# A change to a kernel

A Trainium2 kernel in raw Bass. Each change is traced through the code before it is run; then its result is given, and at the end why.

## The inputs

From the reference program:

~~~python
D_MODEL = 1024
BATCH = 1
SEQ = 1024
DEPTH = 1
DEC_BATCH = 8
DEC_SEQ = 16
PAST_LEN = 512
CHUNK = 64
Q_BLOCK = 128
N_HEADS = 8
QK_NOPE = 64
QK_ROPE = 32
V_HEAD = 64
Q_LORA = 256
KV_LORA = 128
ROPE_THETA = 10000.0
MLA_SCALE = (QK_NOPE + QK_ROPE) ** -0.5
CONV_WIDTH = 512
CONV_K = 3
MIX_WIDTH = N_HEADS * V_HEAD + CONV_WIDTH
IN_WIDTH = Q_LORA + KV_LORA + QK_ROPE + 3 * CONV_WIDTH
SPLITS = [Q_LORA, Q_LORA + KV_LORA, Q_LORA + KV_LORA + QK_ROPE,
          Q_LORA + KV_LORA + QK_ROPE + CONV_WIDTH, Q_LORA + KV_LORA + QK_ROPE + 2 * CONV_WIDTH]
N_MEM = 256
X_HEADS = 4
X_HEAD_DIM = D_MODEL // X_HEADS
X_SCALE = X_HEAD_DIM ** -0.5
N_GROUPS = 4
EXPERTS_PER_GROUP = 8
N_EXPERTS = N_GROUPS * EXPERTS_PER_GROUP
TOP_K = 2
D_EXPERT = 512
MOE_BLOCK = 128
ALPHA = (2 * DEPTH) ** 0.25
BETA = (8 * DEPTH) ** -0.25
LN_EPS = 1e-5
RMS_EPS = 1e-6
kernel_name = "hybrid_mla_shortconv_hiermoe_stream_step"
~~~

The reference program's inputs, by name, type and shape:

~~~text
x_prompt: float32 [1, 1024, 1024]
x_sample: float32 [8, 16, 1024]
cache_kv_latent: float32 [1, 8, 512, 128]
cache_k_rope: float32 [1, 8, 512, 32]
cache_conv: float32 [1, 8, 2, 512]
cache_mem_k: float32 [1, 8, 256, 4, 256]
cache_mem_v: float32 [1, 8, 256, 4, 256]
mem_prompt: float32 [1, 256, 1024]
w_in: float32 [1, 1024, 1952]
q_norm_g: float32 [1, 256]
kv_norm_g: float32 [1, 128]
w_uq: float32 [1, 256, 768]
w_ukv: float32 [1, 128, 1024]
conv_w: float32 [1, 3, 512]
w_out: float32 [1, 1024, 1024]
ln1_g: float32 [1, 1024]
ln1_b: float32 [1, 1024]
w_xq: float32 [1, 1024, 1024]
w_xk: float32 [1, 1024, 1024]
w_xv: float32 [1, 1024, 1024]
w_xo: float32 [1, 1024, 1024]
ln2_g: float32 [1, 1024]
ln2_b: float32 [1, 1024]
w_router_group: float32 [1, 1024, 4]
b_router_group: float32 [1, 4]
w_router_expert: float32 [1, 1024, 32]
b_router_expert: float32 [1, 4, 8]
w_exp_gate: float32 [1, 32, 1024, 512]
w_exp_up: float32 [1, 32, 1024, 512]
w_exp_down: float32 [1, 32, 512, 1024]
ln3_g: float32 [1, 1024]
ln3_b: float32 [1, 1024]
~~~

## The kernel

This version passes the check below. Parts that the changes do not touch are left out, as marked.

~~~python
import concourse.bass as bass
from concourse import mybir
from contextlib import ExitStack, contextmanager
def consts_table():
    import numpy as np
    p = np.arange(128)
    ident = np.eye(128, dtype=np.float32)
    tri = (p[:, None] < p[None, :]).astype(np.float32)
    ones = np.ones((128, 128), np.float32)
    half = 16
    inv = (np.float32(10000.0) ** (-np.arange(half, dtype=np.float32) / np.float32(half))).astype(np.float32)
    rope = np.zeros((128, 9, 64), np.float32)
# ... lines 13 to 36 left out
def encoder_layer_kernel(nc, A, O):
# ... lines 38 to 40 left out
    P, D, NT, PT = 128, 1024, 9, 8
    NB, ROWS, PAST = 8, 16, 512
    H, DN, DR, DV = 8, 64, 32, 64
    HW = DN + DR
    QL, KL, CW = 256, 128, 512
    INW = QL + KL + DR + 3 * CW
    XH, XD, MEM = 4, 256, 256
    NG, EG, NE, FE = 4, 8, 32, 512
    KT = D // P
# ... lines 50 to 80 left out
    u_dram = nc.dram_tensor("u_rows_prompt", [PT * P + 2, CW], f32).ap()
    us_dram = nc.dram_tensor("u_rows_sample", [NB, ROWS + 2, CW], f32).ap()
    gb_dram = nc.dram_tensor("gate_rows", [NT * P, CW], f32).ap()
# ... lines 84 to 88 left out
    with ctx:
        def sb(name, shape, dt=f32):
            return ctx.enter_context(nc.sbuf_tensor(name, shape, dt))[tuple(slice(None) for _ in shape)]
# ... lines 92 to 98 left out
        with nc.sbuf_tensor("x_high0", [P, D], f32r) as first:
            x_high = [first[:, :]]
        conv_w = sb("conv_w_rows", [P, 3, CW])
# ... lines 102 to 107 left out
        zero_row = sb("zero_row", [2, CW])
        with nc.sbuf_tensor("x_high1", [P, D], f32r) as second:
            x_high.append(second[:, :])
        shift2 = sb("shift2", [P, D])
# ... lines 112 to 126 left out
        ARENA, ROUNDED = 47872, 30720
# ... lines 128 to 133 left out
        with nc.sbuf_tensor("below_lows", [P, LOWS[0]], f32), nc.sbuf_tensor("x_low0", [P, D], f32r) as first, \
                nc.sbuf_tensor("between_lows", [P, LOWS[1] - LOWS[0] - D], f32), nc.sbuf_tensor("x_low1", [P, D], f32r) as second:
            x_low += [first[:, :], second[:, :]]
        rounded = sb("rounded", [P, ROUNDED], f32r)
        beside = sb("beside", [P, ARENA - ROUNDED])
        mixTs = beside[:, 46336 - ROUNDED:46336 - ROUNDED + 4 * P].rearrange("p (k c) -> p k c", k=4)
        def area(at, *dims):
            n = 1
            for d in dims:
                n *= d
            assert at + n <= ARENA, (at, dims)
            got, names = arena[:, at:at + n], "abc"[:len(dims)]
            if len(dims) == 1:
                return got
            return got.rearrange(f"p ({' '.join(names)}) -> p {' '.join(names)}",
                                 **{c: d for c, d in zip(names, dims)})
        def pair(at, *dims):
            n = 1
            for d in dims:
                n *= d
            return [area(at + u * n, *dims) for u in (0, 1)]
        WA, KEEP = 0, 3 * KT * D
        w_ukv = area(KEEP, H, DN + DV)
        latT = area(KEEP + 1024, NT * P)
        krTs = area(KEEP + 2176, P)
        memkT = area(KEEP + 2304, KT, MEM)
        memv = area(KEEP + 4352, 2, D)
        ATT = KEEP + 6400
        attn = area(ATT, PT, H * DV)
        VAL = ATT + 4096
        value = area(VAL, PT, H * DV)
        WORK = VAL + 4096
        mem, memT, memk = area(VAL, 2, D), area(VAL + 2048, 2, KT, P), area(ATT + 2 * D, 2, D)
        w_xk, w_xv = area(WA, KT, D), area(WA + 8192, KT, D)
        def high(c):
            return rounded[:, c * 2 * D:c * 2 * D + D]
        def low(c):
            return rounded[:, c * 2 * D + D:(c + 1) * 2 * D]
        w_lat = [area(WA + 16384 + k * (INW - 2 * CW), INW - 2 * CW) for k in range(KT)]
        w_stage = [beside[:, WORK - ROUNDED + o * D:WORK - ROUNDED + (o + 1) * D] for o in (0, 1, 2, 4, 5, 6, 0, 1)]
        assert (LOWS[0], LOWS[1]) == (WORK + 3 * D, WORK + 7552)
        x_a, xT_a = pair(ATT, D), pair(ATT + 2 * D, KT, P)
        w_uq, sq_junk = area(VAL, 2, H * HW), area(VAL + 1536, QL)
        rot_q = [(area(o, H, DR), area(o + H * DR, H, DR)) for o in (VAL + 1792, WORK + 7040)]
        rot_k = [(area(o, 1, DR), area(o + DR, 1, DR)) for o in (VAL + 3776, VAL + 3840)]
        cqn, ckvn, krpad, cqT = pair(VAL + 2304, QL), pair(VAL + 2816, KL), pair(VAL + 3072, HW), pair(VAL + 3264, 2, P)
        kT = pair(WORK, D)
        gbs, us = pair(WORK + 2048, CW), pair(WORK + 4096, CW)
        qrow = pair(WORK + 5120, H * HW)
        q_gain, kv_gain = area(WA + 23808, QL), area(WA + 23808 + QL, KL)
        qh, wk = pair(WA + 16384, PT, HW), pair(WA + 17920, DN)
        qT, pr, prT = pair(WORK + 2048, D), pair(WORK + 4096, D), pair(WORK + 6144, PT, P)
        kr_all = area(WA + 16384, DN + NB * 4 * DR)
        lat_all, lat_new = area(WA + 18048, NB, 4 * KL), area(WA + 22144, NB, KL)
# ... lines 188 to 205 stand in the diff
        qxT_p, probs, probsT = area(40192, KT, 2 * P), pair(42240, D), area(44288, KT, 2 * P)
        q_sample, qxT_s = area(40192, D), conv_w[:, 0:2, :].rearrange("p a c -> p (a c)").rearrange("p (k c) -> p k c", k=KT)
        xr2, res2 = pair(KEEP, D), pair(26624, D)
        qx_b, px_b, pxT_b = area(28928, KT, 32), area(29184, MEM), area(29440, 2, P)
        x2T, po_b = area(29696, KT, P), area(28928 - 256, MEM)
        mk_b, mv_b, mkT_b = area(40192, 2, D), area(42240, 2, D), area(44288, KT, MEM)
        CH = 12
        w_raw = [beside[:, o:o + 4 * D].rearrange("p (k n) -> p k n", k=4) for o in (0, 8448, 12544)]
        def halves(at, n):
            return [[rounded[:, at + (2 * u + s) * n:at + (2 * u + s + 1) * n] for s in (0, 1)] for u in (0, 1)]
        xT_parts, hidT_parts = halves(CH * 2 * D, D), halves(CH * 2 * D + 4 * D, FE)
        xg, yo = ([beside[:, at + u * D:at + (u + 1) * D] for u in (0, 1)] for at in (4 * D, 6 * D))
        hid = [conv_w[:, u, :] for u in (0, 1)]
        MORE = 2 * NT
        at = [36864]
        def route(*dims):
# ... lines 222 to 224 left out
            got, names = beside[:, at[0] - ROUNDED:at[0] - ROUNDED + size], "abc"[:len(dims)]
            at[0] += size
# ... lines 227 to 233 left out
        assert at[0] <= 39168
        at[0] = 47360
# ... lines 236 to 238 left out
        assert at[0] <= ARENA
        r_cmp, r_cmp2 = r_prod.rearrange("p k t e -> p (k t e)")[:, 0:NE * NT].rearrange("p (e t) -> p e t", t=NT), \
            r_prod.rearrange("p k t e -> p (k t) e")
        sel_slot = rounded[:, 26624:26624 + 2 * PT * P].rearrange("p (k t c) -> p k t c", k=2, t=PT)
        sel_blk = rounded[:, 28672:28672 + 2 * NT * NE].rearrange("p (k t e) -> p k t e", k=2, t=NT)
        sel_last = rounded[:, 29248:29248 + 2 * P].rearrange("p (k t c) -> p k t c", k=2, t=1)
        more_slot, more_blk = rounded[:, 26624:26624 + MORE * P].rearrange("p (n c) -> p n c", n=MORE), \
            rounded[:, 29248:29248 + 2 * MORE].rearrange("p (n c) -> p n c", c=2)
        xl = [area(WA + t * D, D) for t in range(NT)]
        gain3, shift3 = area(WA + 9 * D, D), area(WA + 10 * D, D)
        yk = [area(WA + (11 + 2 * t) * D, 2, D) for t in range(NT)]
# ... lines 250 to 253 left out
        T = [ctx.enter_context(nc.psum_tensor(f"T{u}", [P, 1024], f32)) for u in (0, 1)]
# ... lines 255 to 261 left out
        x_in = [sem(f"x_in{u}") for u in (0, 1)]
# ... lines 263 to 265 left out
        w_high, w_low, xT_low = (sem(n) for n in ("w_high", "w_low", "xT_low"))
# ... lines 267 to 281 left out
        ln_in, conv_ready = sem("ln_in"), sem("conv_ready")
        conv_in = [sem(f"conv_in{u}") for u in (0, 1)]
        ring_in = [sem(f"ring_in{r}") for r in range(4)]
        w_used = sem("w_used")
        rowsT_ps, rows_high, rows_low, o_low, product_ps = (sem(n) for n in ("rowsT_ps", "rows_high", "rows_low", "o_low", "product_ps"))
# ... lines 287 to 316 left out
        GB, GC, GV = QL + KL + DR, QL + KL + DR + CW, QL + KL + DR + 2 * CW
# ... lines 318 to 324 left out
        def _(sp):
# ... lines 326 to 336 left out
            for u in (0, 1):
                sp.dma_start(x_a[u], x_p[u * P:(u + 1) * P, :]).then_inc(x_in[u], 16)
# ... lines 339 to 351 left out
            for k in (6, 7):
                sp.wait_ge(w_low, k - 5)
# ... lines 354 to 359 left out
            sp.dma_start(u_dram[0:2, :], zero_row).then_inc(edge_out, 16)
            sp.dma_start(us_dram[:, 0:2, :], cache_conv).then_inc(edge_out, 16)
            def store_rows(tiles):
                for t, u, n in tiles:
                    sp.wait_ge(gates_ready, t + 1)
                    sp.dma_start(gb_dram[ds(t * P, P), :], gbs[u]).then_inc(gb_out[u], 16)
# ... lines 366 to 369 left out
                for t, u, n in tiles:
                    sp.wait_ge(u_ready, t + 1)
                    if isinstance(t, int) and t == PT:
                        for b in range(NB):
                            sp.dma_start(us_dram[b, 2:, :], us[u][b * ROWS:(b + 1) * ROWS, :]).then_inc(edge_out, 16)
                        sp.sem_inc(u_out[u], 16)
                    else:
                        sp.dma_start(u_dram[ds(t * P + 2, P), :], us[u]).then_inc(u_out[u], 16)
# ... lines 378 to 380 left out
            with sp.Fori(0, 3) as j:
                for t, u, n in two(j):
                    sp.wait_ge(xT_ps, t + 1)
                    sp.dma_start(x_a[u], x_p[ds((t + 2) * P, P), :]).then_inc(x_in[u], 16)
                store_rows(two(j))
            sp.wait_ge(xT_ps, 7)
            sp.dma_start(x_a[0], x_s).then_inc(x_in[0], 16)
# ... lines 388 to 396 left out
            for k in range(3):
                sp.dma_start(conv_w[:, k, :], A["conv_w"][0, k:k + 1, :].to_broadcast([P, CW])).then_inc(consts_in, 16)
# ... lines 399 to 410 left out
            sp.dma_start(lat_new[0:ROWS, :, :], lat_s.rearrange("(b r) c -> r b c", r=ROWS)).then_inc(sq_in, 16)
            sp.wait_ge(edge_out, 16 * (2 + NB))
            sp.dma_start(conv_p, u_dram[PT * P:PT * P + 2, :]).then_inc(edge_out, 16)
            sp.dma_start(conv_s, us_dram[:, ROWS:, :]).then_inc(edge_out, 16)
            with sp.Fori(0, 3) as j:
                for h, u, n in two(j):
                    sp.wait_ge(kT_ps, h + 3)
                    load_head(h + 2, u)
# ... lines 419 to 435 stand in the diff
                    sp.wait_ge(norm_out[t % 2], 16 * (t // 2))
                sp.dma_start(xr[t % 2], tokens(x_p, x_s, t)).then_inc(x_in[t % 2], 16)
            def store_x1(t):
# ... lines 439 to 459 stand in the diff
                sp.dma_start(into[t % 2], x1_dram[t * P:(t + 1) * P, :]).then_inc(x_in[t % 2], 16)
            sp.wait_ge(conv_ready, PT)
            for t in (0, 1):
                load_xa(t, xa[0])
            for k in (6, 7):
                sp.wait_ge(w_low, 2 * KT + k - 5)
                sp.dma_start(wq_raw[k][0], w_xq_rows[:, k, :]).then_inc(ring_in[wq_raw[k][1]], 16)
            store_x1(PT - 1)
            sp.wait_ge(rows_low, NT)
            sp.dma_start(gain2, A["ln2_g"].to_broadcast([P, D])).then_inc(ln_in, 16)
            store_x1(PT)
            for t in (2, 3):
                load_xa(t, xa[1])
            sp.wait_ge(w_low, 3 * KT)
            for k in range(4):
                sp.dma_start(wo_raw[k][0], w_xo_rows[:, k, :]).then_inc(ring_in[wo_raw[k][1]], 16)
            for t in range(4, NT):
                sp.wait_ge(rowsT_ps, NT + t - 1)
                load_xa(t, xa[t // 2 if t < PT else 1])
            for k in range(4, KT):
                sp.wait_ge(w_low, 3 * KT + k - 3)
                sp.dma_start(wo_raw[k][0], w_xo_rows[:, k, :]).then_inc(ring_in[wo_raw[k][1]], 16)
            def load_x1(t):
                if t > 1:
                    sp.wait_ge(norm_out[t % 2], 16 * (5 - t % 2 + t // 2))
                    sp.wait_ge(rowsT_ps, 2 * NT + t - 1)
                sp.dma_start(xr2[t % 2], x1_dram[t * P:(t + 1) * P, :]).then_inc(x_in[t % 2], 16)
# ... lines 487 to 493 left out
            sp.wait_ge(rowsT_ps, NT + NT)
# ... lines 495 to 515 left out
            sp.wait_ge(sxo_ps, NB)
# ... lines 517 to 542 left out
            for t in range(NT):
                sp.dma_start(xl[t], x2_dram[t * P:(t + 1) * P, :]).then_inc(ln_in, 16)
            sp.dma_start(gain3, A["ln3_g"].to_broadcast([P, D])).then_inc(ln_in, 16)
            sp.dma_start(shift3, A["ln3_b"].to_broadcast([P, D])).then_inc(ln_in, 16)
# ... lines 547 to 555 left out
            sp.wait_ge(edge_out, 16 * (4 + NB))
# ... lines 557 to 561 left out
        def _(pe):
            for two_ahead in (kT_ps, ctx_ps):
                pe.sem_inc(two_ahead, 2)
            def transposes(out, rows, n, width=P):
                for k in range(n):
                    got = nc.tensor.transpose(out[:, k * P:(k + 1) * P] if width == P else out[0:width, k * P:(k + 1) * P],
                                              rows[:, k * width:(k + 1) * width], ident)
                return got
            def product(out, lhsT, w, cols, halves=(0, 1)):
                for half, (c0, c1) in zip(halves, cols):
                    for k in range(KT):
                        w_k = w[k] if isinstance(w, list) else w[:, k, :]
                        got = nc.tensor.matmul(out[:, half * 512:half * 512 + c1 - c0], lhsT[:, k, :], w_k[:, c0:c1],
# ... lines 575 to 599 left out
            def project(tiles):
                for t, u, n in tiles:
                    pe.wait_ge(x_in[u], 16 * n + 16)
# ... lines 603 to 607 left out
                for t, u, n in tiles:
                    pe.wait_ge(w_low, KT)
                    pe.wait_ge(xT_low, t + 1)
                    for c in (0, CW):
                        for x, parts in ((x_high[u], (high, low)), (x_low[u], (high,))):
                            for k in range(KT):
                                for part in parts:
                                    got = nc.tensor.matmul(T[u][:, c:c + CW], x[:, k * P:(k + 1) * P], part(k)[:, c:c + CW],
                                                           start=(k == 0 and part is high and x is x_high[u]),
# ... lines 617 to 695 left out
            def turn_cache(b):
# ... lines 697 to 700 left out
                for c in range(4):
                    at = (4 * b + c) * DR
                    got = nc.tensor.transpose(T[1][0:HW, 512 + c * P:512 + (c + 1) * P], kr_all[:, at:at + HW], ident)
                got.then_inc(latb_ps, 1)
            def cache_scores(b):
                u, new = b % 2, slice(b * ROWS, (b + 1) * ROWS)
# ... lines 707 to 709 left out
                nc.tensor.matmul(M[u][:, PAST:PAST + ROWS], q_lat, latT[:, PT * P + b * ROWS:PT * P + (b + 1) * ROWS], start=True, stop=False)
                nc.tensor.matmul(M[u][:, PAST:PAST + ROWS], q_rope, krTs[0:HW, new], start=False, stop=True)
                nc.tensor.matmul(M[u][:, 0:PAST], q_lat, latTb[u], start=True, stop=False)
                nc.tensor.matmul(M[u][:, 0:PAST], q_rope, krTb[u][0:HW, :], start=False, stop=True).then_inc(sb_ps, 1)
            def turn_probs_of(b):
# ... lines 715 to 717 left out
                transposes(T[0], p_b[b % 2], 4)
                nc.tensor.transpose(T[0][0:ROWS, 512:512 + P], p_b[b % 2][:, PAST:], ident).then_inc(pTb_ps, 1)
            def weigh_cache(b):
# ... lines 721 to 724 left out
                nc.tensor.matmul(M[u][:, 0:P], lat_new[0:ROWS, b, :], pT_b[u][0:ROWS, 4, :], start=False, stop=True).then_inc(ctx_ps, 1)
# ... lines 726 to 732 left out
            for b in range(NB):
# ... lines 734 to 736 left out
                if b + 2 < NB:
# ... lines 738 to 740 left out
            turn_probs_of(NB - 1)
            weigh_cache(NB - 1)
            pe.wait_ge(ctx_done, 2 + NB)
# ... lines 744 to 748 left out
            def three_products(out, hi, lo, k):
                for x, parts in ((hi, (high, low)), (lo, (high,))):
                    for c in (0, 512):
                        for part in parts:
                            got = nc.tensor.matmul(out[:, c:c + 512], x[k], part(k)[:, c:c + 512],
                                                   start=(k == 0 and x is hi and part is high), stop=(k == KT - 1 and x is lo))
                return got
            def chunks(rows):
                return [rows[:, k * P:(k + 1) * P] for k in range(KT)]
            def turn_mix(t):
                u = t % 2
                pe.wait_ge(conv_ready, t + 1)
                if t == 0:
                    pe.wait_ge(sq_ready, 2 + 1)
                if t > 1:
                    pe.wait_ge(rows_high, t - 1)
# ... lines 765 to 771 stand in the diff
                if t < PT:
                    turn_mix(t + 1)
                pe.wait_ge(rows_high, t + 1)
                pe.wait_ge(rows_low, t + 1)
                if t == 0:
                    pe.wait_ge(w_low, 2 * KT)
                if t > 1:
                    pe.wait_ge(sum_done, t - 1)
                for k in range(KT):
# ... lines 781 to 792 stand in the diff
                for h in range(XH):
                    for c in (0, 1):
# ... lines 795 to 803 stand in the diff
                for u in (0, 1):
                    if j == 0:
                        pe.wait_ge(sum_done, NT - u)
                    else:
                        pe.wait_ge((oT_first, oT_second)[u], j)
                    for h in range(XH):
                        for c in (0, 1):
                            got = nc.tensor.matmul(M[u][:, h * MEM:(h + 1) * MEM], qxT_p[:, 2 * h + c, u * P:(u + 1) * P], memkT[:, 2 * h + c, :],
# ... lines 812 to 814 left out
                pe.wait_ge(probs_ready, 2 * j + u + 1)
                transposes(T[u], probs[u], KT).then_inc(pT_ps, 1)
            def weigh_memory(j):
                pe.wait_ge(probsT_first, j + 1)
                pe.wait_ge(probsT_second, j + 1)
                for d in range(KT):
                    for c in (0, 1):
                        got = nc.tensor.matmul(M[d // 4][:, (d % 4) * 256:(d % 4 + 1) * 256], memv[:, c, d * P:(d + 1) * P],
# ... lines 823 to 831 stand in the diff
                if j > 0:
                    pe.wait_ge(probsT_first, j)
                    pe.wait_ge(probsT_second, j)
                if j < 3:
                    turn_x1(2 * j + 2, xa[j + 1][0])
                    turn_x1(2 * j + 3, xa[j + 1][1])
                else:
                    turn_x1(PT, xa[1][0])
                cross_scores(j)
                if j < 3:
                    queries(j + 1)
                    pe.wait_ge(qT_ready, H + 4 * j + 8)
# ... lines 844 to 850 stand in the diff
                if j == 3:
                    pe.wait_ge(qT_ready, H + 16 + 1)
                turn_probs(j, 1)
                if j == 3:
                    pe.wait_ge(probsT_first, 4)
                    transposes(T[0], q_sample, KT).then_inc(pT_ps, 1)
                weigh_memory(j)
            def turn_memory(b, c):
# ... lines 859 to 872 left out
            def turn_weights(b):
                pe.wait_ge(sb_exp, NB + b + 1)
                transposes(T[1][:, 256:512], px_b, 2).then_inc(pTb_ps, 1)
            def weigh_memory_rows(b):
                pe.wait_ge(pTb_ready, NB + b + 1)
# ... lines 878 to 890 left out
            def outward(t, ks):
                u = t % 2
                for k in ks:
                    if k == 0:
                        pe.wait_ge(rows_high, 2 * NT + t + 1)
# ... lines 896 to 900 left out
                    if t == 0:
                        pe.wait_ge(w_low, 3 * KT + k + 1)
                    got = three_products(M[u], chunks(rows_hi[u]), chunks(rows_lo[u]), k)
                    if t == PT:
                        got.then_inc(w_used, 1)
                if k == KT - 1 and t < PT:
                    got.then_inc(product_ps, 1)
            def turn_x2(t):
                pe.wait_ge(norm_ready, NT + t + 1)
                pe.wait_ge(mkT_hi, min(t + 2, NB))
                if t > 0:
                    pe.wait_ge(x2T_ready, t)
                transposes(T[0], xr2[t % 2], KT).then_inc(rowsT_ps, 1)
# ... lines 914 to 938 left out
            weigh_memory_rows(NB - 1)
            turn_x2(PT - 1)
            turn_memory_rows(NB - 1)
# ... lines 942 to 966 left out
            def split_product(out, x, w, c, first, last):
                for n, (xs, ws) in enumerate(((0, 0), (0, 1), (1, 0))):
                    got = nc.tensor.matmul(out, x[xs], (high, low)[ws](w)[:, c:c + 512], start=(first and n == 0), stop=(last and n == 2))
# ... lines 970 to 1003 left out
            def turn_strided(out, rows, n):
                for k in range(n):
                    got = nc.tensor.transpose(out[:, k * P:(k + 1) * P], rows.rearrange("p (c k) -> p k c", k=n)[:, k, :], ident)
# ... lines 1007 to 1056 left out
        def _(act):
# ... lines 1058 to 1062 left out
            def split_gates(chunks):
                for k in chunks:
                    act.wait_ge(raw_in[2], 96 if k < 6 else 128)
                    nc.scalar.copy(high(k), w_stage[k]).then_inc(w_high, 1)
# ... lines 1067 to 1072 left out
            act.wait_ge(w_low, KT)
            act.wait_ge(mem_out, 32)
            def project(tiles):
                for t, u, n in tiles:
                    act.wait_ge(xT_ps, t + 1)
                    nc.scalar.copy(xT_a[u].rearrange("p k c -> p (k c)"), T[u][:, :]).then_inc(xT_ready, 1)
                    nc.scalar.copy(x_high[u], T[u][:, :]).then_inc(xT_ready, 1)
# ... lines 1080 to 1114 left out
            act.wait_ge(edge_out, 16 * (2 + NB))
# ... lines 1116 to 1128 left out
            nc.scalar.mul(qTs[0:HW], M[0][0:HW, :].rearrange("p (h b r) -> p b h r", h=H, b=NB), MLA_SCALE).then_inc(sq_ready, 1)
            def turn_cache(b):
# ... lines 1131 to 1134 left out
                nc.scalar.copy(latTb[u], T[1][:, 0:512])
                nc.scalar.copy(krTb[u][DN:HW, :], T[1][DN:HW, 512:1024]).then_inc(latb_ready, 1)
            def probs_turned(b):
                act.wait_ge(pTb_ps, b + 1)
                nc.scalar.copy(pT_b[b % 2][:, 0:4, :].rearrange("p c q -> p (c q)"), T[0][:, 0:512])
                nc.scalar.copy(pT_b[b % 2][0:ROWS, 4, :], T[0][0:ROWS, 512:512 + P]).then_inc(pTb_ready, 1)
            turn_cache(0)
            act.wait_ge(sq_ps, 3)
            nc.scalar.copy(qabs, M[1][:, :].rearrange("p (h b r) -> p b h r", h=H, b=NB)).then_inc(sq_ready, 1)
            turn_cache(1)
            act.wait_ge(win_lo_in, 16 * KT + 16 * KT)
            for b in range(NB):
# ... lines 1147 to 1149 left out
                nc.scalar.activation(p_b[b % 2], M[b % 2][:, 0:PAST + ROWS], ACT.Exp, bias=negmax[b % 2][:, 0:1], scale=1.0,
                                     accum_out=rsum[b % 2][:, 0:1]).then_inc(sb_exp, 1)
                if b + 2 < NB:
                    turn_cache(b + 2)
                if b > 0:
                    act.wait_ge(w_low, KT + b - 1)
                nc.scalar.copy(high(b), w_out_raw[b]).then_inc(w_high, 1)
            probs_turned(NB - 1)
            act.wait_ge(mixTs_ps, 1)
            nc.scalar.copy(mixTs.rearrange("p k c -> p (k c)"), T[0][:, 0:512]).then_inc(sq_ready, 1)
            for t in range(NT):
                u = t % 2
                act.wait_ge(rowsT_ps, t + 1)
                if t > 1:
# ... lines 1164 to 1188 stand in the diff
                    turn_x1(2 * j + 2)
                    turn_x1(2 * j + 3)
                else:
                    turn_x1(PT)
                for u in (0, 1):
                    act.wait_ge(negmax_ready, PT * H + 2 * j + u + 1)
                    for h in range(XH):
                        got = nc.scalar.activation(probs[u][:, h * MEM:(h + 1) * MEM], M[u][:, h * MEM:(h + 1) * MEM], ACT.Exp,
                                                   bias=xmax[u][:, h:h + 1], scale=1.0, accum_out=xsum[u][:, h:h + 1])
                    got.then_inc(exp_done, 1)
                if j < 3:
                    queries(j + 1)
                else:
                    for k in range(KT):
                        raw, slot, landed = wo_raw[k]
                        act.wait_ge(ring_in[slot], landed)
                        act.wait_ge(w_used, KT + k + 1)
                        nc.scalar.copy(high(k), raw).then_inc(w_high, 1)
# ... lines 1207 to 1219 left out
            def out_high(t):
# ... lines 1221 to 1224 left out
                nc.scalar.copy(rows_hi[t % 2], oT[:, t, :, :].rearrange("p k c -> p (k c)")).then_inc(rows_high, 1)
            def memory_rows(b):
                act.wait_ge(sxo_ps, b + 1)
                act.wait_ge(sb_p, NB + b + 1)
                nc.scalar.activation(po_b, T[1][:, 512:768], ACT.Copy, scale=rinv[b % 2][:, 0:1]).then_inc(sxo_rows, 1)
            def memory_rows_turned(b):
                act.wait_ge(sxoT_ps, b + 1)
                nc.scalar.copy(oT[:, PT, :, b * ROWS:(b + 1) * ROWS].rearrange("p (h d) r -> p d h r", h=XH),
                               T[1][:, 768:].rearrange("p (d h r) -> p d h r", d=2, h=XH)[:, :, :, 0:ROWS]).then_inc(sxo_done, 1)
            def turn_x2(t):
                act.wait_ge(rowsT_ps, 2 * NT + t + 1)
# ... lines 1236 to 1239 left out
            for t in range(PT):
# ... lines 1241 to 1245 left out
                if t > 0:
                    act.wait_ge(sb_ps, NB + t)
# ... lines 1248 to 1250 left out
                act.wait_ge(sb_negmax, NB + t + 1)
# ... lines 1252 to 1255 left out
                act.wait_ge(pTb_ps, NB + t + 1)
                nc.scalar.copy(pxT_b.rearrange("p c q -> p (c q)"), T[1][:, 256:512]).then_inc(pTb_ready, 1)
            memory_rows(NB - 1)
            turn_x2(PT - 1)
            memory_rows_turned(NB - 1)
            act.wait_ge(sxo_done, NB)
            out_high(PT)
            def split_gate_up(b, chunks):
                for c in chunks:
                    if c % 4 == 0:
                        act.wait_ge(raw_in[c // 4], 32 * b + 32)
                    if isinstance(b, int) and b == 0:
                        act.wait_ge(w_used, 2 * KT + c + 1)
                    else:
                        act.wait_ge(gu_used, 8 * b - 8 + c + 1)
                    nc.scalar.copy(high(c), w_raw[c // 4][:, c % 4, :]).then_inc(gu_high, 1)
            def split_down(b, chunks):
                for c in chunks:
                    if c == 0:
                        act.wait_ge(raw_in[2], 16 * b + 16 * KT + 16)
                    if isinstance(b, int) and b == 0:
                        act.wait_ge(w_used, 3 * KT)
                    else:
                        act.wait_ge(down_used, 4 * b - 4 + c + 1)
                    nc.scalar.copy(high(8 + c), w_raw[2][:, c, :]).then_inc(down_high, 1)
# ... lines 1281 to 1285 left out
            softmax(0, slice(0, PT))
            split_gate_up(0, range(KT))
            turn_x2(PT)
            softmax(1, slice(PT, NT))
# ... lines 1290 to 1337 left out
            act.wait_ge(ln_in, 48 + 16 * (NT + 2))
# ... lines 1339 to 1356 left out
        def _(dve):
# ... lines 1358 to 1365 left out
            def take_low(out, x, highs):
                return nc.vector.tensor_tensor(out, x, highs.bitcast(f32), ALU.subtract)
            def split_gates(chunks):
                for k in chunks:
                    dve.wait_ge(w_high, k + 1)
                    take_low(low(k), w_stage[k], high(k)).then_inc(w_low, 1)
# ... lines 1372 to 1378 left out
            def turn_rows(t, x, heads, rot):
                half = DR // 2
                cos = rope[:, ds(t, 1), 0:DR].to_broadcast([P, heads, DR])
                msin = rope[:, ds(t, 1), DR:DR + half].to_broadcast([P, heads, half])
                sin = rope[:, ds(t, 1), DR + half:].to_broadcast([P, heads, half])
                a, b = rot
                nc.vector.tensor_tensor(a, x, cos, ALU.mult)
                nc.vector.tensor_tensor(b[:, :, 0:half], x[:, :, half:], msin, ALU.mult)
                nc.vector.tensor_tensor(b[:, :, half:], x[:, :, 0:half], sin, ALU.mult).then_inc(dve_step, step.next())
                dve.wait_ge(dve_step, step.value())
                return a, b
            def project(tiles):
                for t, u, n in tiles:
                    dve.wait_ge(xT_ready, 2 * t + 2)
                    take_low(x_low[u], T[u][:, :], x_high[u]).then_inc(xT_low, 1)
# ... lines 1394 to 1400 left out
                for t, u, n in tiles:
                    dve.wait_ge(gates_ready, t + 1)
                    nc.vector.tensor_tensor(us[u], T[u][:, 0:CW], us[u], ALU.mult).then_inc(u_ready, 1)
# ... lines 1404 to 1444 left out
            def cache_context(b):
                dve.wait_ge(ctx_ps, b + 3)
                nc.vector.tensor_copy(ctxT[:, :, b * ROWS:(b + 1) * ROWS], M[b % 2][:, 0:P].rearrange("p (h r) -> p h r", h=H)).then_inc(ctx_done, 1)
            for b in range(NB):
                u = b % 2
                dve.wait_ge(sb_ps, b + 1)
                nc.vector.tensor_reduce(negmax[u][:, 0:1], M[u][:, 0:PAST + ROWS], AX.X, ALU.max, negate=True).then_inc(sb_negmax, 1)
                dve.wait_ge(sb_exp, b + 1)
                nc.vector.reciprocal(rinv[u][:, 0:1], rsum[u][:, 0:1]).then_inc(dve_step, step.next())
                dve.wait_ge(dve_step, step.value())
                nc.vector.tensor_scalar(p_b[u], p_b[u], rinv[u][:, 0:1], None, ALU.mult).then_inc(sb_p, 1)
                if b > 0:
                    cache_context(b - 1)
# ... lines 1458 to 1464 stand in the diff
                dve.wait_ge(sum_done, n + 1)
                nc.vector.bn_stats(stats[u][:, 0:6], r[u][:, 0:512])
                nc.vector.bn_stats(stats[u][:, 6:12], r[u][:, 512:]).then_inc(dve_step, step.next())
                dve.wait_ge(dve_step, step.value())
                dve.sem_inc(waited, 1)
                nc.vector.bn_aggr(moments[u][:, :], stats[u][:, :]).then_inc(var_ready, 1)
            def norm_rows(n, u, x, r, gain, shift):
                dve.wait_ge(rstd_ready, n + 1)
# ... lines 1473 to 1478 left out
            def mix_low(t):
                u = t % 2
                dve.wait_ge(rows_high, t + 1)
                if t < PT:
                    take_low(rows_lo[u], T[u][:, :], rows_hi[u]).then_inc(rows_low, 1)
                else:
                    take_low(rows_lo[u][:, 0:512], mixTs.rearrange("p k c -> p (k c)"), rows_hi[u][:, 0:512])
                    take_low(rows_lo[u][:, 512:], T[u][:, 512:], rows_hi[u][:, 512:]).then_inc(rows_low, 1)
            def add_first(t):
                dve.wait_ge(x_in[t % 2], 16 * (5 - t % 2 + t // 2 + 1))
                if t < PT:
                    dve.wait_ge(product_ps, t + 1)
                add_rows(t, t % 2, xr, res)
# ... lines 1492 to 1509 stand in the diff
            for j in range(PT // 2):
                if j < 3:
                    turn_x1(2 * j + 2)
                    turn_x1(2 * j + 3)
                else:
                    turn_x1(PT)
                for u in (0, 1):
                    dve.wait_ge(s_ps, PT * H + 2 * j + u + 1)
                    nc.vector.tensor_reduce(xmax[u][:, :], M[u][:, :].rearrange("p (h m) -> p h m", h=XH), AX.X, ALU.max,
                                            negate=True).then_inc(negmax_ready, 1)
                for u in (0, 1):
                    dve.wait_ge(exp_done, 2 + PT * H + 2 * j + u + 1)
                    nc.vector.reciprocal(xsum[u][:, :], xsum[u][:, :]).then_inc(dve_step, step.next())
                    dve.wait_ge(dve_step, step.value())
                    weights = probs[u].rearrange("p (h m) -> p h m", h=XH)
                    nc.vector.tensor_tensor(weights, weights, xsum[u][:, :].unsqueeze(2).to_broadcast([P, XH, MEM]),
                                            ALU.mult).then_inc(probs_ready, 1)
                if j == 3:
                    for k in range(KT):
                        dve.wait_ge(w_high, 3 * KT + k + 1)
                        take_low(low(k), wo_raw[k][0], high(k)).then_inc(w_low, 1)
# ... lines 1531 to 1542 left out
            dve.wait_ge(ln_in, 48)
# ... lines 1544 to 1581 left out
            def split_gate_up(b, chunks):
                for c in chunks:
                    dve.wait_ge(gu_high, 8 * b + c + 1)
                    take_low(low(c), w_raw[c // 4][:, c % 4, :], high(c)).then_inc(gu_low, 1)
            def split_down(b, chunks):
                for c in chunks:
                    dve.wait_ge(down_high, 4 * b + c + 1)
                    take_low(low(8 + c), w_raw[2][:, c, :], high(8 + c)).then_inc(down_low, 1)
            for t in range(NT):
                u = t % 2
                if t < PT:
                    b = t
                    if b > 0:
                        dve.wait_ge(sb_ps, NB + b)
                    nc.vector.tensor_copy(qx_b[:, :, 0:ROWS], qxT_s[:, :, b * ROWS:(b + 1) * ROWS]).then_inc(sxq_ready, 1)
                    dve.wait_ge(mkT_ps, 2 * b + 2)
                    nc.vector.tensor_copy(mkT_b[:, :, P:], T[0][:, :].rearrange("p (k c) -> p k c", k=KT)).then_inc(mkT_hi, 1)
                    dve.wait_ge(sb_ps, NB + b + 1)
                    nc.vector.tensor_reduce(negmax[0][:, 0:1], T[1][:, 0:MEM], AX.X, ALU.max, negate=True).then_inc(sb_negmax, 1)
                    dve.wait_ge(sb_exp, NB + b + 1)
                    nc.vector.reciprocal(rinv[b % 2][:, 0:1], rsum[0][:, 0:1]).then_inc(sb_p, 1)
                    dve.wait_ge(product_ps, PT + t + 1)
                else:
                    add_logits(PT - 1)
                    pick_experts(slice(0, PT), PT)
                    split_gate_up(0, range(4))
                    dve.wait_ge(w_used, 3 * KT)
                dve.wait_ge(x_in[u], 16 * (3 * (5 - u) + t // 2 + 1))
# ... lines 1610 to 1626 left out
            find_slots(slice(0, PT), PT, 0, sel_slot)
            add_logits(PT)
            pick_experts(slice(PT, NT), 1)
            find_slots(slice(PT, NT), 1, 1, sel_last)
# ... lines 1631 to 1635 left out
            def gathered_low(b, u):
                dve.wait_ge(xgT_high, b + 1)
                take_low(xT_parts[u][1], T[0][:, :], xT_parts[u][0]).then_inc(xgT_low, 1)
# ... lines 1639 to 1641 left out
            def hidden_low(b, u):
                dve.wait_ge(hidT_high, b + 1)
                take_low(hidT_parts[u][1], T[1][:, 0:512], hidT_parts[u][0]).then_inc(hidT_low, 1)
# ... lines 1645 to 1716 left out
            dve.wait_ge(ln_in, 48 + 16 * (NT + 2))
# ... lines 1718 to 1769 left out
        def _(pool):
# ... lines 1771 to 1785 left out
                    inverse_root(rrms[u][:, :], sumsq[u][:, :], RMS_EPS).then_inc(rrms_ready, 1)
            with pool.Fori(0, PT // 2) as j, step.loop(j, 2, PT // 2):
                latents(two(j))
            latents(LAST_TILE)
            pool.wait_ge(kT_ps, 2 + H)
            pool.wait_ge(o_done, 2 + PT * H)
            nc.gpsimd.memset(kr_all[:, 0:DN], 0.0)
            for u in (0, 1):
                got = nc.gpsimd.memset(krTb[u][0:DN, :], 0.0)
# ... lines 1795 to 1806 stand in the diff
                pool.wait_ge(pool_step, step.value())
                nc.gpsimd.tensor_tensor(out, out, cv[:, 2, :], ALU.add).then_inc(pool_step, step.next())
                pool.wait_ge(pool_step, step.value())
                nc.gpsimd.tensor_tensor(out, out, cv[:, 3, :], ALU.mult).then_inc(conv_ready, 1)
# ... lines 1811 to 1822 stand in the diff
                nc.gpsimd.tensor_tensor(rows_lo[t % 2], oT[:, t, :, :].rearrange("p k c -> p (k c)"), rows_hi[t % 2].bitcast(f32),
                                        ALU.subtract).then_inc(o_low, 1)
            out_low(0)
            for t in range(PT):
                if t < PT - 1:
                    out_low(t + 1)
                deviation(NT + t, t % 2)
            out_low(PT)
# ... lines 1831 to 1865 left out
            pool.wait_ge(ln_in, 48 + 16 * (NT + 2))
# ... lines 1867 to 1909 left out
~~~

## The check

Each version is built for the chip and then run in the instruction-level simulator with its race detector on. The run must end, and the outputs must be finite and agree with the reference within bounds. A version can fail by a data race, a semaphore race, a deadlock, NaN or inf, wrong values, a read of memory that it has not written, or a refusal by the build. The simulator fills memory that was never written with NaN and refuses most reads of bytes that still belong to an earlier tile.

## Change 1, to the kernel above

~~~diff
--- before.py
+++ after.py
@@ -188,18 +188,19 @@
         q_s, pT_b = area(WA + 23168, H, HW), pair(WA + 23168, 5, P)
         wukT, ctxT = area(VAL, H, P), area(VAL + 2048, H, P)
         qabs, qTs = area(VAL + 1024, NB, H, ROWS), area(VAL + 3072, NB, H, ROWS)
-        latTb, krTb, p_b = pair(WORK, PAST), pair(WORK + 1056, PAST), pair(WORK + 2112, PAST + ROWS)
+        latTb, krTb, p_b = pair(KEEP + 1024, PAST), pair(41216, PAST), [area(at, PAST + ROWS) for at in (WA + 17472, 42240)]
         w_out_raw = [below[:, 8192 + k * D:8192 + (k + 1) * D] for k in range(KT)]
         ring = [below[:, at:at + D] for at in (16384, 17408, 18432, 19456)]
         ring += [beside[:, at - ROUNDED:at - ROUNDED + D] for at in (41216, 42240)]
         wq_raw = [(ring[k % 6], *((0, 112) if k < 6 else (k - 5, 32))) for k in range(KT)]
         wo_raw = [(ring[k % 4], *((3, 80) if k < 4 else (k - 4, (128, 48, 48, 96)[k - 4]))) for k in range(KT)]
         rows_hi, rows_lo = ([rounded[:, 20480 + u * 2048 + half * D:20480 + u * 2048 + half * D + D] for u in (0, 1)] for half in (0, 1))
-        x1T_hi, x1T_lo = (rounded[:, 20480 + half * 2048:22528 + half * 2048].rearrange("p (k c) -> p k c", k=KT) for half in (0, 1))
+        x1T_lo = rounded[:, 22528:24576].rearrange("p (k c) -> p k c", k=KT)
+        x1T_hi = [x.rearrange("p (k c) -> p k c", k=KT // 2) for x in x_high]
         gain1, shift1 = area(KEEP, D), area(KEEP + D, D)
         xr, res = pair(VAL, D), pair(VAL + 2048, D)
         cv0, cv1 = area(VAL + 8192, 4, CW), area(39168, 4, CW)
-        conv_rows = pair(46848, CW)
+        conv_rows = [area(at, CW) for at in (46848, 47360, 45312, 45824)]
         gain2 = area(46336, D)
         xa = [pair(43264, D)] + [pair(KEEP, D)] * 3
         oT = beside[:, ATT - ROUNDED:ATT - ROUNDED + NT * D].rearrange("p (t k c) -> p t k c", t=NT, k=KT)
@@ -419,17 +420,12 @@
             sp.wait_ge(kT_ps, 2 + H)
             sp.dma_start(kr_all[:, DN:].rearrange("p (b c) -> p b c", b=NB), cache_kr).then_inc(cache_in[1], 16)
             def load_conv(t):
-                w = 0 if t == 0 or t % 2 == 1 else 1
+                w = (t + 1) % 2
                 cv = (cv0, cv1)[w]
-                if t > 0:
-                    sp.wait_ge(conv_ready, 1 if t < 3 else t - 1)
-                if t == PT:
-                    for k in range(3):
-                        for b in range(NB):
-                            sp.dma_start(cv[b * ROWS:(b + 1) * ROWS, k, :], us_dram[b, k:k + ROWS, :]).then_inc(conv_in[w], 16)
-                else:
-                    for k in range(3):
-                        sp.dma_start(cv[:, k, :], u_dram[t * P + k:(t + 1) * P + k, :]).then_inc(conv_in[w], 16)
+                if t > 1:
+                    sp.wait_ge(conv_ready, t - 1)
+                for k in range(3):
+                    sp.dma_start(cv[:, k, :], u_dram[t * P + k:(t + 1) * P + k, :]).then_inc(conv_in[w], 16)
                 sp.dma_start(cv[:, 3, :], gb_dram[t * P:(t + 1) * P, :]).then_inc(conv_in[w], 16)
             def load_x(t):
                 if t > 1:
@@ -439,21 +435,19 @@
                 sp.wait_ge(norm_ready, t + 1)
                 sp.dma_start(x1_dram[t * P:(t + 1) * P, :], xr[t % 2]).then_inc(norm_out[t % 2], 16)
             sp.wait_ge(o_done, 2 + PT * H)
-            load_conv(0)
-            load_conv(1)
+            for t in range(4):
+                load_conv(t)
             sp.wait_ge(mixTs_ps, 1)
             load_x(0)
             for dst, name in ((gain1, "ln1_g"), (shift1, "ln1_b")):
                 sp.dma_start(dst, A[name].to_broadcast([P, D])).then_inc(ln_in, 16)
-            load_conv(2)
             load_x(1)
             for k in range(6):
                 sp.dma_start(wq_raw[k][0], w_xq_rows[:, k, :]).then_inc(ring_in[wq_raw[k][1]], 16)
-            load_conv(3)
             for t in range(PT - 1):
+                if t + 4 < PT:
+                    load_conv(t + 4)
                 store_x1(t)
-                if t + 4 <= PT:
-                    load_conv(t + 4)
                 load_x(t + 2)
             def load_xa(t, into):
                 sp.wait_ge(norm_out[t % 2], 16 * (t // 2 + 1))
@@ -765,7 +759,11 @@
                     pe.wait_ge(rows_low, t - 1)
                 if t < PT:
                     transposes(T[u], attn[:, t, :], 4)
-                transposes(T[u][:, 512:], conv_rows[u], 4).then_inc(rowsT_ps, 1)
+                transposes(T[u][:, 512:], conv_rows[t % 4], 4).then_inc(rowsT_ps, 1)
+            def turn_x1(t, rows):
+                u = t % 2
+                pe.wait_ge(x_in[u], 16 * (2 * (5 - u) + t // 2 + 1))
+                transposes(T[u], rows, KT).then_inc(rowsT_ps, 1)
             turn_mix(0)
             for t in range(NT):
                 u = t % 2
@@ -781,12 +779,10 @@
                     got = three_products(M[u], chunks(rows_hi[u]), chunks(rows_lo[u]), k)
                     if t == PT:
                         got.then_inc(w_used, 1)
+                        if k in (1, 3):
+                            turn_x1(k // 2, xa[0][k // 2])
                 if t < PT:
                     got.then_inc(product_ps, 1)
-            def turn_x1(t, rows):
-                u = t % 2
-                pe.wait_ge(x_in[u], 16 * (2 * (5 - u) + t // 2 + 1))
-                transposes(T[u], rows, KT).then_inc(rowsT_ps, 1)
             def queries(j):
                 pe.wait_ge(rows_high, NT + 2 * j + 2)
                 pe.wait_ge(rows_low, NT + 2 * j + 2)
@@ -795,9 +791,12 @@
                         d = 2 * h + c
                         out = T[h // 2][:, (h % 2) * 512 + c * 256:(h % 2) * 512 + (c + 1) * 256]
                         for k in range(KT):
-                            nc.tensor.matmul(out, high(k)[:, d * P:(d + 1) * P], x1T_hi[:, k, :], start=(k == 0), stop=False)
+                            if j == 0 and d == 0:
+                                pe.wait_ge(w_low, 2 * KT + k + 1)
+                            hi = x1T_hi[k // 4][:, k % 4, :]
+                            nc.tensor.matmul(out, high(k)[:, d * P:(d + 1) * P], hi, start=(k == 0), stop=False)
                             nc.tensor.matmul(out, high(k)[:, d * P:(d + 1) * P], x1T_lo[:, k, :], start=False, stop=False)
-                            got = nc.tensor.matmul(out, low(k)[:, d * P:(d + 1) * P], x1T_hi[:, k, :], start=False, stop=(k == KT - 1))
+                            got = nc.tensor.matmul(out, low(k)[:, d * P:(d + 1) * P], hi, start=False, stop=(k == KT - 1))
                     got.then_inc(qT_ps, 1)
             def cross_scores(j):
                 pe.wait_ge(qT_ready, H + 4 * j + 4)
@@ -823,9 +822,6 @@
                                                probsT[:, 2 * (d // 2) + c, :], start=(c == 0), stop=(c == 1))
                     if d % 4 == 3:
                         got.then_inc(av_ps, 1)
-            turn_x1(0, xa[0][0])
-            turn_x1(1, xa[0][1])
-            pe.wait_ge(w_low, 3 * KT)
             queries(0)
             for j in range(PT // 2):
                 pe.wait_ge(qT_ready, H + 4 * j + 4)
@@ -844,7 +840,7 @@
                 else:
                     pe.wait_ge(rows_high, NT + NT)
                     pe.wait_ge(rows_low, NT + NT)
-                    hi, lo = ([x[:, k, 0:P] for k in range(KT)] for x in (x1T_hi, x1T_lo))
+                    hi, lo = [x1T_hi[k // 4][:, k % 4, 0:P] for k in range(KT)], [x1T_lo[:, k, 0:P] for k in range(KT)]
                     for k in range(KT):
                         three_products(T[1], hi, lo, k).then_inc(w_used, 1)
                 turn_probs(j, 0)
@@ -1164,25 +1160,33 @@
                     act.wait_ge(product_ps, t - 1)
                 if t < PT:
                     nc.scalar.copy(rows_hi[u], T[u][:, :]).then_inc(rows_high, 1)
-                else:
+                if t == 5:
+                    act.wait_ge(conv_ready, PT - 1)
+                    for b in range(NB):
+                        for k in range(3):
+                            nc.scalar.dma_start(cv1[b * ROWS:(b + 1) * ROWS, k, :], us_dram[b, k:k + ROWS, :]).then_inc(conv_in[1], 16)
+                    nc.scalar.dma_start(cv1[:, 3, :], gb_dram[PT * P:, :]).then_inc(conv_in[1], 16)
+                if t == PT:
                     nc.scalar.copy(rows_hi[u][:, 0:512], mixTs.rearrange("p k c -> p (k c)"))
                     nc.scalar.copy(rows_hi[u][:, 512:], T[u][:, 512:]).then_inc(rows_high, 1)
+            def turn_x1(t):
+                act.wait_ge(rowsT_ps, NT + t + 1)
+                at = slice((t % 2) * P, (t % 2 + 1) * P)
+                for g in (0, 1):
+                    got = nc.scalar.copy(x1T_hi[g][:, :, at], T[t % 2][:, g * 512:(g + 1) * 512].rearrange("p (k c) -> p k c", k=KT // 2))
+                got.then_inc(rows_high, 1)
             for k in range(KT):
                 raw, slot, landed = wq_raw[k]
                 act.wait_ge(ring_in[slot], landed)
                 act.wait_ge(w_used, k + 1)
                 nc.scalar.copy(high(k), raw).then_inc(w_high, 1)
-            def turn_x1(t):
-                act.wait_ge(rowsT_ps, NT + t + 1)
-                nc.scalar.copy(x1T_hi[:, :, (t % 2) * P:(t % 2 + 1) * P], T[t % 2][:, :].rearrange("p (k c) -> p k c", k=KT)).then_inc(rows_high, 1)
+                if k in (2, 4):
+                    turn_x1(k // 2 - 1)
             def queries(j):
                 for h in range(XH):
                     act.wait_ge(qT_ps, H + 4 * j + h + 1)
                     nc.scalar.mul(qxT_p[:, 2 * h:2 * h + 2, :].rearrange("p c q -> p (c q)"), T[h // 2][:, (h % 2) * 512:(h % 2 + 1) * 512],
                                   X_SCALE).then_inc(qT_ready, 1)
-            act.wait_ge(w_used, KT)
-            turn_x1(0)
-            turn_x1(1)
             queries(0)
             for j in range(PT // 2):
                 if j < 3:
@@ -1458,7 +1462,6 @@
                 dve.wait_ge(w_high, KT + b + 1)
                 take_low(low(b), w_out_raw[b], high(b)).then_inc(w_low, 1)
             cache_context(NB - 1)
-            dve.wait_ge(ln_in, 32)
             dve.wait_ge(consts_in, 16 * 11)
             def add_rows(n, u, x, r):
                 nc.vector.scalar_tensor_tensor(r[u], x[u], ALPHA, M[u][:, :], ALU.mult, ALU.add).then_inc(sum_done, 1)
@@ -1492,18 +1495,23 @@
             mix_low(0)
             for t in range(PT):
                 mix_low(t + 1)
+                if t == 1:
+                    dve.wait_ge(ln_in, 32)
                 if t > 0:
                     norm_rows(t - 1, (t - 1) % 2, xr, res, gain1, shift1).then_inc(norm_ready, 1)
                 add_first(t)
+            def turn_x1(t):
+                dve.wait_ge(rows_high, NT + t + 1)
+                at = slice((t % 2) * P, (t % 2 + 1) * P)
+                for g in (0, 1):
+                    got = take_low(x1T_lo[:, 4 * g:4 * g + 4, at], T[t % 2][:, g * 512:(g + 1) * 512].rearrange("p (k c) -> p k c", k=KT // 2),
+                                   x1T_hi[g][:, :, at])
+                got.then_inc(rows_low, 1)
             for k in range(KT):
                 dve.wait_ge(w_high, 2 * KT + k + 1)
                 take_low(low(k), wq_raw[k][0], high(k)).then_inc(w_low, 1)
-            def turn_x1(t):
-                dve.wait_ge(rows_high, NT + t + 1)
-                at = slice((t % 2) * P, (t % 2 + 1) * P)
-                take_low(x1T_lo[:, :, at], T[t % 2][:, :].rearrange("p (k c) -> p k c", k=KT), x1T_hi[:, :, at]).then_inc(rows_low, 1)
-            turn_x1(0)
-            turn_x1(1)
+                if k in (2, 4):
+                    turn_x1(k // 2 - 1)
             norm_rows(PT - 1, 1, xr, res, gain1, shift1).then_inc(norm_ready, 1)
             add_first(PT)
             norm_rows(PT, 0, xr, res, gain1, shift1).then_inc(norm_ready, 1)
@@ -1795,12 +1803,12 @@
             got.then_inc(pads_zero, 1)
             pool.wait_ge(consts_in, 16 * 11)
             def convolve(t):
-                w = 0 if t == 0 or t % 2 == 1 else 1
+                w = (t + 1) % 2
                 cv = (cv0, cv1)[w]
-                pool.wait_ge(conv_in[w], 64 * ((t + 3) // 2 if w == 0 else t // 2) if t < PT else 64 * 3 + 16 * (3 * NB + 1))
-                if t > 1:
-                    pool.wait_ge(rowsT_ps, t - 1)
-                out = conv_rows[t % 2]
+                pool.wait_ge(conv_in[w], 64 * (t // 2 + 1) if t < PT else 64 * 4 + 16 * (3 * NB + 1))
+                if t > 3:
+                    pool.wait_ge(rowsT_ps, t - 3)
+                out = conv_rows[t % 4]
                 nc.gpsimd.tensor_tensor(cv[:, 0:3, :], cv[:, 0:3, :], conv_w[:, :, :], ALU.mult).then_inc(pool_step, step.next())
                 pool.wait_ge(pool_step, step.value())
                 nc.gpsimd.tensor_tensor(out, cv[:, 0, :], cv[:, 1, :], ALU.add).then_inc(pool_step, step.next())
@@ -1811,12 +1819,12 @@
             def deviation(n, u):
                 pool.wait_ge(var_ready, n + 1)
                 inverse_root(rstd[u][:, :], moments[u][:, 1:2], LN_EPS).then_inc(rstd_ready, 1)
-            convolve(0)
-            convolve(1)
+            for t in range(4):
+                convolve(t)
             for t in range(PT):
-                if t + 2 < NT:
-                    convolve(t + 2)
                 deviation(t, t % 2)
+                if t + 4 < NT:
+                    convolve(t + 4)
             deviation(PT, 0)
             def out_low(t):
                 pool.wait_ge(rows_high, 2 * NT + t + 1)
~~~

### Trace

1. Hunks in order.
- Addresses: `latTb` to KEEP+1024, `krTb` to 41216, `p_b` to 17472 and 42240. `x1T_hi` leaves `rounded` for the two `x_high` views. `conv_rows` grows from two to four.
- SP: `load_conv` uses `w = (t + 1) % 2`, four tiles go early, and tile 8 leaves SP.
- PE: `conv_rows[t % 4]`; `turn_x1(0)` and `turn_x1(1)` move inside the tile-8 product; `queries` waits on `w_low` per chunk.
- ACT: DMAs for tile 8 at `t == 5`; `turn_x1` split in two and placed in the wq loop.
- DVE: the `ln_in` 32 wait moves to t == 1; `turn_x1` moves likewise.
- Pool: `convolve` has new counts and order.

2. Addresses. KEEP = 24576, ATT = 30976, VAL = 35072, WORK = 39168. `latTb` is 25600..26624 and `latT` is 25600..26752. Does it destroy live latents? `cache_scores` reads `latT` from column PT*P, which is 26624, just past `latTb`. The prompt columns feed PE work placed before `turn_cache`, and ACT copies after PE's transposes. TensorE matmuls complete in program order, so this closes. `shift1` (25600..26624) is loaded after `sp.wait_ge(mixTs_ps, 1)`, behind all of PE's `latTb` reads.

3. `p_b[0]` is 17472..18000, between `kr_all` (ends 17472) and `lat_all` (18048). `krTb` is 41216..42240 and `p_b[1]` is 42240..42768; they share ring[4] and ring[5], which are loaded after mixTs_ps. The old `qT` there is finished, since Pool waits `o_done` 2 + PT*H. Closed. `cv1` is 39168..41216, now clear of all of them, so filling it early is safe.

4. `conv_rows` occupy 46848, 47360, 45312 and 45824, each 512 long. `mixTs` is 46336..46848, `cv0` is 43264..45312, and the last row ends at 47872 = ARENA. `prT` is done by `o_done`. `gain2` (46336..47360) comes after `rows_low` NT. Closed.

5. Convolution counts. cv1 takes tiles 0, 2, 4, 6 (64 each, 256) and then 25 DMAs: 256 + 400 = 656, the Pool's `64 * 4 + 16 * (3 * NB + 1)`. cv0 takes 1, 3, 5, 7: tile 7 waits 64 * (7 // 2 + 1) = 256. A reload of tile t waits `conv_ready` t - 1, so convolve(t - 2) has finished with that buffer. ACT's tile 8 waits `conv_ready` 7, meaning convolve(6) is done and `conv_in[1]` stands at 256. No two loads share a count in flight. Output tile t waits rowsT_ps t - 3, when PE has read tile t - 4 from the same row.

6. Can ACT at t == 5 hang? convolve(6) follows deviation(2), which needs add_first(2), hence product 2 and the load of x tile 2. SP issues that load in its first trip after `store_x1(0)`, which needs norm_rows(0) at DVE's t = 1. SP's `load_conv(6)` waits conv_ready 5, and convolve(4) comes after deviation(0). None of these waits on ACT beyond rows already copied. ACT earlier passes `edge_out` 16 * (2 + NB), which covers the `us_dram` rows. The `gb_out` wait is left out; any wait SP made before its conv loads reaches ACT through conv_ready. convolve(8) follows deviation(4), and PE needs it at turn_mix(8). No cycle.

7. Early transposes. At t = 8 PE has waited rows_high 9 and rows_low 9, so T[0] and T[1] have been read. The product is in M[0], other banks. `xa[0]` is 43264..45312, the `cv0` range; SP waits `conv_ready` PT, so convolve(7) is finished. x_in counts are 16 * 11 and 16 * 9, matching 5 + 5 + 1 and 4 + 4 + 1. ACT takes turn_x1(0) after k = 2 and turn_x1(1) after k = 4, while PE issues them after k = 1 and k = 3. DVE follows in the same order. SP's chunks 6 and 7 come after the xa loads. No cycle.

8. `x1T_lo` is 22528..24576, which is `rows_hi[1]` and `rows_lo[1]`. Product 7 was issued on PE before the transposes DVE depends on. Safe. `queries(0)` waits rows counts NT + 2 and each `w_low`. add_first(8) follows DVE's whole wq loop, behind w_used 8. The `ln_in` wait at t == 1 precedes norm_rows(0), the first user of `gain1`. Closed.

9. Where does `x1T_hi` live? `with nc.sbuf_tensor("x_high0", ...)` closes at once, then `conv_w = sb("conv_w_rows", [P, 3, CW])` is allocated. `x_high1` closes in the same way and is followed by `shift2 = sb("shift2", [P, D])`, of exactly its size. The names therefore overlay: `x_high[0]` on `conv_w[:, 0:2]`, and `x_high[1]` on `shift2`.

10. `conv_w` half: the first ACT write is behind rowsT_ps 10, and PE reached that after turn_mix(8), so after conv_ready 9. All convolutions are over. `qxT_s` and `hid` reuse these bytes later, behind PE's last query product. This half closes.

11. `shift2` half: when are its contents loaded, and are they still wanted? ln_in accounts for gain1 and shift1 (32), gain2 (48), then nine `xl` plus gain3 and shift3 (`48 + 16 * (NT + 2)`). None of that is shift2. The remaining visible constant semaphore is `consts_in`; DVE waits `consts_in, 16 * 11` just before the normalisation helpers, though it does not read `conv_w` there. This points to shift2 being loaded with `conv_w`, before the mix. The load itself lies in left-out lines, so this is an inference from the counts.

12. If so, ACT's `nc.scalar.copy(x1T_hi[g][:, :, at], ...)` with g = 1 overwrites all 1024 columns of shift2, columns 0:P of each chunk by turn_x1(0) and P: by turn_x1(1), and again up to tile 8. The diff adds no reload. The second normalisation, much later, would add transposed x1 values as its bias. They are finite. The load is ordered ahead of ACT through Pool's consts_in wait and conv_ready, so no race would be reported first.

13. Weighing. Counts, orders and the other moved buffers close. The riskiest access is `x1T_hi[1]` over `shift2`; nothing printed restores it, and the ln_in arithmetic argues against a late load on that semaphore. The forecast is wrong values from the second layer norm; the remaining doubt is the unseen load.

Verdict before the run: it gives wrong values (chance of passing: 33 in 100).

### Result

The version read memory that it had not written, or went out of bounds.

~~~text
RuntimeError: Attempt to read data for sbuf tensor shift2 (id: 18) accessed memory that's potentially conflicting with
  - x_high1 (line 109, 
~~~

## Trying a fix

Step 12 found this overwrite; only the form of failure differs. In the message, id 18 belongs to `shift2`, the tensor being read, and line 109 to `x_high1`'s allocation; the text is cut after that. The second half of `x1T_hi` needs f32r bytes that hold no live constant.

~~~diff
--- before.py
+++ after.py
@@ -135,4 +135,6 @@
                 nc.sbuf_tensor("between_lows", [P, LOWS[1] - LOWS[0] - D], f32), nc.sbuf_tensor("x_low1", [P, D], f32r) as second:
             x_low += [first[:, :], second[:, :]]
+        with nc.sbuf_tensor("below_x1", [P, 39168], f32), nc.sbuf_tensor("x1_second", [P, D], f32r) as second:
+            x1_second = second[:, :]
         rounded = sb("rounded", [P, ROUNDED], f32r)
         beside = sb("beside", [P, ARENA - ROUNDED])
@@ -197,5 +199,5 @@
         rows_hi, rows_lo = ([rounded[:, 20480 + u * 2048 + half * D:20480 + u * 2048 + half * D + D] for u in (0, 1)] for half in (0, 1))
         x1T_lo = rounded[:, 22528:24576].rearrange("p (k c) -> p k c", k=KT)
-        x1T_hi = [x.rearrange("p (k c) -> p k c", k=KT // 2) for x in x_high]
+        x1T_hi = [x.rearrange("p (k c) -> p k c", k=KT // 2) for x in (x_high[0], x1_second)]
         gain1, shift1 = area(KEEP, D), area(KEEP + D, D)
         xr, res = pair(VAL, D), pair(VAL + 2048, D)
~~~

The new view covers 39168..40192, so `shift2` keeps its load. Its last earlier user is `cv1`, finished at `conv_ready` 9; its next is `oT[:, PT]`, rewritten whole after PE's last query product. `qxT_p` starts at 40192. The likely risks are a left-out user of these bytes and the overlay's base, which follows the pattern of `x_low0`. The weight favours a pass. Chance of passing: 82 in 100.

The patched version passed the check.

The run confirms that the second half of `x1T_hi` can live at 39168..40192 and that the first half may stay over `conv_w`; the patched version was not run on a chip. The patch cures the fault: `shift2` is no longer overwritten. It adds no wait and keeps the early transposes. It gives up 1024 words per partition between `cv1` and `oT[:, PT]`. The left-out users it feared did not show.

## Why change 1 failed

The deciding rule comes from the check, which "refuses most reads of bytes that still belong to an earlier tile": a write through a view of a released tensor makes the bytes that tensor's again until they are written under the newer name. Before the change, the printed writes through `x_high` were in `project`; the later fill of `shift2`, likely in left-out lines, came after them and protected the read.

A chip would likely give wrong values (not run): the code leaves x1 values where the shift should stand, and nothing printed reloads it.

The trace in hindsight. Steps 9, 11 and 12 found the overlay, the likely early fill and the overwrite. Step 13 went wrong with "The forecast is wrong values from the second layer norm". It assumed that the run would reach the output comparison.

Step 12 had already made that assumption in "would add transposed x1 values as its bias": it asked whether a race would be reported first, but not whether the read itself would be allowed. With the overlay and the early fill inferred, the check's rule on ownership would have turned the forecast from wrong values into a refused read.

Step 10, which closed the `conv_w` half, holds: the patched version keeps that half and passes. The counts of steps 5 and 7 hold too.

To carry over. When a change writes again through a view of a released SBUF tensor, find the tensor that now owns those bytes and its later reads. In this simulator, most reads under the new name after a write under the old one are refused before any value is compared, unless the bytes read were written again under the new name in between.
